# Prologue reordering: memory projections ahead of the input norm, and later loading of the scan constants

A Trainium2 kernel in raw Bass, reviewed for correctness before it was run.

## The reference

~~~python
import jax, jax.numpy as jnp
from jax import lax
import numpy as np
D_MODEL = 1024
BATCH = 1
SEQ = 512
DEPTH = 1
EPS = 1e-6
N_MEM = 256
BRANCH_WIDTH = 512
N_BRANCH = 3
HG_HEADS = 4
HG_DK = 128
HG_DV = 128
HG_WIDTH = HG_HEADS * HG_DV
HG_CHUNK = 64
SC_WIDTH = BRANCH_WIDTH
SC_KERNEL = 3
MX_HEADS = 4
MX_HD = 128
MX_WIDTH = MX_HEADS * MX_HD
IN_SPLITS = tuple(BRANCH_WIDTH * i for i in range(1, 10))
IN_COLS = 9 * BRANCH_WIDTH + N_BRANCH * D_MODEL
PEER_HEADS = 8
PEER_NKEYS = 128
PEER_N = PEER_NKEYS * PEER_NKEYS
PEER_DQ = 256
PEER_TOPK = 16
PEER_TOKEN_BLOCK = 128
kernel_name = "hybrid_hgrn2_shortconv_memattn_peer_encoder"
def rms_norm(x, g):
    xf = x.astype(jnp.float32)
    y = xf * lax.rsqrt(jnp.mean(xf * xf, axis=-1, keepdims=True) + EPS)
    return (y * g.astype(jnp.float32)).astype(x.dtype)
def hgrn2_chunk_scan(q, k, v, log_f):
    B, S, H, _ = q.shape
    C = HG_CHUNK
    n = S // C
    to_chunks = lambda t: t.reshape(B, n, C, H, t.shape[-1]).transpose(0, 3, 1, 2, 4)
    q, k, v, log_f = map(to_chunks, (q, k, v, log_f))
    G = jnp.cumsum(log_f, axis=3)
    G_ref = G[:, :, :, C // 2 - 1:C // 2, :]
    q_r = q * jnp.exp(G - G_ref)
    k_r = k * jnp.exp(G_ref - G)
    scores = jnp.einsum('bhncd,bhnsd->bhncs', q_r, k_r)
    mask = jnp.tril(jnp.ones((C, C), dtype=bool))
    intra = jnp.einsum('bhncs,bhnse->bhnce', jnp.where(mask, scores, 0.0), v)
    G_last = G[:, :, :, -1:, :]
    dS = jnp.einsum('bhncd,bhnce->bhnde', k * jnp.exp(G_last - G), v)
    decay = jnp.exp(G_last[:, :, :, 0, :])
    def step(S_prev, inp):
        dS_c, dec_c = inp
        return dec_c[..., None] * S_prev + dS_c, S_prev
    S0 = jnp.zeros((B, H, q.shape[-1], v.shape[-1]), jnp.float32)
    _, S_start = lax.scan(step, S0, (jnp.moveaxis(dS, 2, 0), jnp.moveaxis(decay, 2, 0)))
    S_start = jnp.moveaxis(S_start, 0, 2)
    inter = jnp.einsum('bhncd,bhnde->bhnce', q * jnp.exp(G), S_start)
    o = intra + inter
    return o.transpose(0, 2, 3, 1, 4).reshape(B, S, H, v.shape[-1])
def hgrn2_direction(q, v, z, lb, reverse):
    B, S = z.shape[:2]
    zf = z.astype(jnp.float32)
    log_f = jnp.log(lb + (1.0 - lb) * jax.nn.sigmoid(zf))
    k = (1.0 - lb) * jax.nn.sigmoid(-zf)
    heads = lambda t: t.reshape(B, S, HG_HEADS, HG_DK)
    args = (heads(q), heads(k), v.reshape(B, S, HG_HEADS, HG_DV), heads(log_f))
    if reverse:
        args = tuple(jnp.flip(t, axis=1) for t in args)
    o = hgrn2_chunk_scan(*args)
    return jnp.flip(o, axis=1) if reverse else o
def token_mixers(h, mem, w_in, lb, hg_norm_g, sc_conv_w, mem_norm_g, w_mem_kv, w_branch, w_out):
    B, S, _ = h.shape
    proj = h @ w_in
    hq, hi, hf_fwd, hf_bwd, hg, sb, sc, sh, mq, gates = jnp.split(proj, IN_SPLITS, axis=-1)
    q = jax.nn.silu(hq.astype(jnp.float32))
    v = hi.astype(jnp.float32)
    o = hgrn2_direction(q, v, hf_fwd, lb[0], False) + hgrn2_direction(q, v, hf_bwd, lb[1], True)
    o = o * lax.rsqrt(jnp.mean(o * o, axis=-1, keepdims=True) + EPS)
    y_hg = (o.reshape(B, S, HG_WIDTH) * hg_norm_g.astype(jnp.float32)
            * jax.nn.silu(hg.astype(jnp.float32))).astype(h.dtype)
    u = sc * sh
    conv = lax.conv_general_dilated(u, sc_conv_w[:, None, :], window_strides=(1,), padding='SAME',
                                    dimension_numbers=('NWC', 'WIO', 'NWC'),
                                    feature_group_count=SC_WIDTH)
    y_sc = sb * conv
    m = rms_norm(mem, mem_norm_g)
    mk, mv = jnp.split(m @ w_mem_kv, 2, axis=-1)
    qh = mq.reshape(B, S, MX_HEADS, MX_HD)
    kh = mk.reshape(B, N_MEM, MX_HEADS, MX_HD)
    vh = mv.reshape(B, N_MEM, MX_HEADS, MX_HD)
    logits = jnp.einsum('bshd,bmhd->bhsm', qh, kh).astype(jnp.float32) * (MX_HD ** -0.5)
    p = jax.nn.softmax(logits, axis=-1).astype(h.dtype)
    y_mx = jnp.einsum('bhsm,bmhd->bshd', p, vh).reshape(B, S, MX_WIDTH)
    branches = jnp.stack([y_hg, y_sc, y_mx], axis=2)
    projected = jnp.einsum('bsnc,ncd->bsnd', branches, w_branch)
    gate = jax.nn.sigmoid(gates.reshape(B, S, N_BRANCH, D_MODEL))
    merged = jnp.sum(gate * projected, axis=2)
    return merged @ w_out
def peer(h, w_q, sub_keys, u, v):
    B, S, D = h.shape
    T = B * S
    hf = h.reshape(T, D)
    q = (hf @ w_q).reshape(T, PEER_HEADS, 2, PEER_DQ // 2).astype(jnp.float32)
    s = jnp.einsum('thpd,hpkd->thpk', q, sub_keys.astype(jnp.float32))
    top_s, top_i = lax.top_k(s, PEER_TOPK)
    cand_s = (top_s[:, :, 0, :, None] + top_s[:, :, 1, None, :]).reshape(T, PEER_HEADS, -1)
    cand_i = (top_i[:, :, 0, :, None] * PEER_NKEYS + top_i[:, :, 1, None, :]).reshape(T, PEER_HEADS, -1)
    best_s, best_pos = lax.top_k(cand_s, PEER_TOPK)
    expert_idx = jnp.take_along_axis(cand_i, best_pos, axis=-1)
    gate = jax.nn.softmax(best_s, axis=-1).astype(h.dtype)
    nb = T // PEER_TOKEN_BLOCK
    def block(args):
        xb, idxb, gb = args
        ub = jnp.take(u, idxb, axis=0)
        act = jax.nn.gelu(jnp.einsum('td,thkd->thk', xb, ub), approximate=False)
        vb = jnp.take(v, idxb, axis=0)
        return jnp.einsum('thk,thkd->td', gb * act, vb)
    out = lax.map(block, (hf.reshape(nb, PEER_TOKEN_BLOCK, D),
                          expert_idx.reshape(nb, PEER_TOKEN_BLOCK, PEER_HEADS, PEER_TOPK),
                          gate.reshape(nb, PEER_TOKEN_BLOCK, PEER_HEADS, PEER_TOPK)))
    return out.reshape(B, S, D)
def setup_inputs(seed: int = 0) -> dict:
    key = jax.random.key(seed)
    ks = jax.random.split(key, 20)
    f32 = jnp.float32
    nrm = lambda k, shape, scale: jax.random.normal(k, shape, f32) * scale
    gain = lambda k, shape: 1.0 + 0.05 * jax.random.normal(k, shape, f32)
    return {
        "x": nrm(ks[0], (BATCH, SEQ, D_MODEL), 1.0),
        "mem": nrm(ks[1], (BATCH, N_MEM, D_MODEL), 1.0),
        "norm_mix_g": gain(ks[2], (DEPTH, D_MODEL)),
        "w_in": nrm(ks[3], (DEPTH, D_MODEL, IN_COLS), D_MODEL ** -0.5),
        "hg_lb": nrm(ks[4], (DEPTH + 1, 2, HG_WIDTH), 0.1),
        "hg_norm_g": gain(ks[5], (DEPTH, HG_WIDTH)),
        "sc_conv_w": nrm(ks[6], (DEPTH, SC_KERNEL, SC_WIDTH), SC_KERNEL ** -0.5),
        "mem_norm_g": gain(ks[7], (DEPTH, D_MODEL)),
        "w_mem_kv": nrm(ks[8], (DEPTH, D_MODEL, 2 * MX_WIDTH), D_MODEL ** -0.5),
        "w_branch": nrm(ks[9], (DEPTH, N_BRANCH, BRANCH_WIDTH, D_MODEL), BRANCH_WIDTH ** -0.5),
        "w_out": nrm(ks[10], (DEPTH, D_MODEL, D_MODEL), D_MODEL ** -0.5),
        "norm_ffn_g": gain(ks[11], (DEPTH, D_MODEL)),
        "peer_w_q": nrm(ks[12], (DEPTH, D_MODEL, PEER_HEADS * PEER_DQ), D_MODEL ** -0.5),
        "peer_sub_keys": nrm(ks[13], (DEPTH, PEER_HEADS, 2, PEER_NKEYS, PEER_DQ // 2), (PEER_DQ // 2) ** -0.5),
        "peer_u": nrm(ks[14], (DEPTH, PEER_N, D_MODEL), D_MODEL ** -0.5),
        "peer_v": nrm(ks[15], (DEPTH, PEER_N, D_MODEL), D_MODEL ** -0.5),
        "final_norm_g": gain(ks[16], (D_MODEL,)),
    }
def reference(x, mem, norm_mix_g, w_in, hg_lb, hg_norm_g, sc_conv_w, mem_norm_g, w_mem_kv,
              w_branch, w_out, norm_ffn_g, peer_w_q, peer_sub_keys, peer_u, peer_v, final_norm_g):
    lb_table = jnp.cumsum(jax.nn.softmax(hg_lb.astype(jnp.float32), axis=0), axis=0)
    for l in range(DEPTH):
        h = rms_norm(x, norm_mix_g[l])
        x = x + token_mixers(h, mem, w_in[l], lb_table[l], hg_norm_g[l], sc_conv_w[l],
                             mem_norm_g[l], w_mem_kv[l], w_branch[l], w_out[l])
        h = rms_norm(x, norm_ffn_g[l])
        x = x + peer(h, peer_w_q[l], peer_sub_keys[l], peer_u[l], peer_v[l])
    return rms_norm(x, final_norm_g)
_drawn_inputs = setup_inputs
def setup_inputs(seed=0):
    import zlib
    import numpy as np
    out = dict(_drawn_inputs(seed))
    spreads = {}
    factors = {'hg_lb': 8.0,
     'hg_norm_g': 4.009,
     'mem_norm_g': 8.0,
     'norm_ffn_g': 8.0,
     'peer_w_q': 4.457,
     'peer_sub_keys': 4.439,
     'peer_u': 4.87,
     'peer_v': 4.419}
    for name, (base, spread) in spreads.items():
        noise = np.random.default_rng([zlib.crc32(name.encode()), seed]).standard_normal(out[name].shape)
        drawn = base * np.exp(spread * noise) if base else spread * noise
        out[name] = __import__('jax').numpy.asarray(drawn.astype(out[name].dtype))
    for name, factor in factors.items():
        out[name] = (out[name] * factor).astype(out[name].dtype)
    return out
~~~

## The kernel before

This version passed the check below.

Parts that the change does not touch are left out, as marked.

~~~python
from contextlib import ExitStack
import numpy as np
import concourse.bass as bass
from concourse import mybir
F32 = mybir.dt.float32
U32 = mybir.dt.uint32
BF16 = mybir.dt.bfloat16
ALU = mybir.AluOpType
ACT = mybir.ActivationFunctionType
AX_X = mybir.AxisListType.X
P = 128
T = 512
D = 1024
KD = D // P
NT = T // P
HALF = 256
TPH = HALF // P
HALVES = T // HALF
NMEM = 256
H = 4
CH = 64
NCH = T // CH
BW = 512
BC = BW // P
EPS = 1e-6
NEG = -3.0e38
HP = 16
PH = 8
NK = 128
TOP = 16
SLOTS = PH * TOP
RING = 6
GROUP = 2
QH = 4
HQ = PH // QH
SHARE = {"best": 5.0, "look": 4.0, "conv": 2.6, "mq": 2.6, "branch": 3.8, "logits": 2.0, "values": 2.0, "hg": 4.0,
         "wout": 2.6, "ffn": 2.0, "turn": 1.5, "query": 2.6, "keys": 1.0}
FIRST_END = (24, 48, 72)
MORE_END = (24, 48, 72)
WSLOTS = 4
WCOLS = 256
CAND_ROWS = ((0, 1, 16), (1, 1, 8), (2, 1, 5), (3, 1, 4), (4, 4, 3), (8, 8, 1))
NCAND = sum(ni * nj for _, ni, nj in CAND_ROWS)
COL_Q, COL_V, COL_F, COL_B, COL_HG, COL_SB, COL_SC, COL_SH, COL_MQ, COL_GATE = (BW * i for i in range(10))
C_ID, C_ONE, C_IOTA = 0, 128, 256
C_N = C_IOTA + NCAND
S_MF, S_MB, S_KEEP = 0, 128, 256
S_N = S_KEEP + T
V_MIX, V_MEM, V_LB, V_HG, V_CONV = 0, 8, 16, 32, 36
V_N = 48
BRANCH_ORDER = (1, 2, 0)
def constants():
    c, m = np.zeros((P, C_N), np.float32), np.zeros((P, S_N), np.float32)
    c[:, C_ID:C_ID + P] = np.eye(P)
    c[:, C_ONE:C_ONE + P] = 1.0
    s, t = np.arange(P)[:, None], np.arange(P)[None, :]
    same = s // CH == t // CH
    m[:, S_MF:S_MF + P] = same & (s <= t)
    m[:, S_MB:S_MB + P] = same & (s >= t)
    m[:, S_KEEP:S_KEEP + T] = np.arange(T) % CH != 0
    c[:, C_IOTA:] = np.arange(NCAND)
    return c, m
def plan():
    steps = [("norm_mem",), ("norm_in",)]
    steps += [("kv", b) for b in range(4)]
    steps += [("z", d, b) for d in range(2) for b in range(2)]
    steps += [("q", b) for b in range(2)] + [("v", b) for b in range(2)]
    def mixers(f):
        conv = [("conv", f, ch // 2, ch % 2, w) for ch in range(BC) for w in "ChB"]
        mq = [("mq", f, h // 2, h % 2) for h in range(H)]
        att = [(k, f, *h) for h in range(H) for k, h in (("logits", (h,)), ("hg", (h // 2, h % 2)), ("values", (h,)))]
        br = {n: [("branch", f, n, b, c) for b in range(4) for c in range(2)] for n in range(3)}
        return conv, mq, att, br
    def tail(f):
        return [("wout", f, b, t) for b in range(4) for t in range(TPH)] + [("ffn", f)], \
            [("turn", f, t) for t in range(TPH)]
    def scores(f, g):
        return [s for b in (2 * g, 2 * g + 1) for s in (("query", f, b, 0), ("query", f, b, 1), ("keys", f, b))]
    def topk(t, g):
        return [("best", t, g), ("look", t, g)]
    conv, mq, att, br = mixers(0)
    side = conv + mq + br[1]
    for s in [("logf",)] + [s for h in range(H) for s in (("elem", h, 0), ("elem", h, 1), *["side"] * 4, ("intra", h, 0),
# ... lines 84 to 92 left out
    def mixed(main, other, every):
        out, other = [], list(other)
        for i, s in enumerate(main):
            out.append(s)
            if (i + 1) % every == 0 and other:
                out.append(other.pop(0))
        return out + other
# ... lines 100 to 108 left out
    def gather(n):
        nonlocal slot
        while n > 0:
# ... lines 112 to 117 left out
            if k + m == SLOTS:
                steps.append(("drain", t))
                if t + 1 < NT:
                    steps.append(("open", t + 1))
                    pending.append(("last", t))
                else:
                    steps.append(("last", t))
    def spread(todo, until):
# ... lines 126 to 201 left out
def build(nc, a, out):
# ... lines 203 to 220 left out
    with ExitStack() as ctx:
        def sb(name, shape, dt=F32):
            return ctx.enter_context(nc.sbuf_tensor(name, shape, dt))
        def sem(name):
            return ctx.enter_context(nc.semaphore(name))
# ... lines 226 to 234 left out
        W = sb("W", [P, WSLOTS, KD * WCOLS])
# ... lines 236 to 240 left out
        score = ys[:, :].rearrange("p (t k) -> p t k", t=TPH)
        mx = sb("mx", [P, KD * HALF])
        merged = mx[:, :].rearrange("p (k t) -> p k t", k=KD)
        mqT = y[2]
        prob = ys[:, 3 * BC * HALF:3 * BC * HALF + 512].rearrange("p (t m) -> p t m", t=TPH)
        probT = ys[:, 3 * BC * HALF + 512:4096].rearrange("p (m t) -> p m t", m=2)
        WIN = HALF + 1
# ... lines 248 to 257 left out
        AR = RING * 2 * D + NT * D + TPH * D + 3 * HP * TOP + 2 * PH * NCAND + 3 * SLOTS + TOP * NCAND + 2 * NT * SLOTS
# ... lines 259 to 265 left out
        sgn = cut(2 * H * T).rearrange("p (d h t) -> p d h t", d=2, h=H)
        sqx = arena[:, 0:KD * T].rearrange("p (k t) -> p k t", k=KD)
        memT = arena[:, KD * T:KD * T + KD * NMEM].rearrange("p (k t) -> p k t", k=KD)
        sqm = arena[:, KD * T + KD * NMEM:KD * T + 2 * KD * NMEM].rearrange("p (k t) -> p k t", k=KD)
        qT = cut(H * T).rearrange("p (h t) -> p h t", h=H)
        v = cut(NT * BW).rearrange("p (t e) -> p t e", t=NT)
        cumG, dref, expn, dlast = ([cut(T) for _ in range(2)] for _ in range(4))
        kdn = [cut(NT * 2 * P).rearrange("p (j i d) -> p j i d", j=NT, i=2) for _ in range(2)]
        PT = [cut(NT * P) for _ in range(2)]
        state = [cut(NCH * P).rearrange("p (n e) -> p n e", n=NCH) for _ in range(2)]
        decay = [cut(NCH) for _ in range(2)]
        hcst = cut(S_N)
        at[0] = 0
        ring = cut(RING * 2 * D).rearrange("p (s n) -> p s n", s=RING)
        h2 = cut(NT * D).rearrange("p (t n) -> p t n", t=NT)
        x2 = cut(TPH * D).rearrange("p (t n) -> p t n", t=TPH)
        tv, tif = (cut(HP * TOP).rearrange("p (s k) -> p s k", s=HP) for _ in range(2))
        ti = cut(HP * TOP).bitcast(U32).rearrange("p (s k) -> p s k", s=HP)
        cs, ci = (cut(PH * NCAND).rearrange("p (h c) -> p h c", h=PH) for _ in range(2))
        bs, posf = (cut(SLOTS).rearrange("p (h k) -> p h k", h=PH) for _ in range(2))
        pos = cut(SLOTS).bitcast(U32).rearrange("p (h k) -> p h k", h=PH)
        eq = cut(TOP * NCAND).rearrange("p (k c) -> p k c", k=TOP)
        gate = cut(NT * SLOTS).rearrange("p (t s) -> p t s", t=NT)
        idx = cut(NT * SLOTS).bitcast(U32).rearrange("p (t s) -> p t s", t=NT)
        banks = [ctx.enter_context(nc.psum_tensor(f"bank{i}", [P, 512], F32)) for i in range(6)]
        wide = ctx.enter_context(nc.psum_tensor("wide", [P, 1024], F32))
        bankA, bankB = banks[0:2], banks[2:4]
        tp, scb = banks[4], banks[5]
        x_in, c_in, mem_in, late_in = sem("x_in"), sem("c_in"), sem("mem_in"), sem("late_in")
        w_in = [sem(f"w_in{i}") for i in range(WSLOTS)]
        A_full, A_free = sem("A_full"), sem("A_free")
        B_full, B_free = sem("B_full"), sem("B_free")
        v_ord, a_ord = sem("v_ord"), sem("a_ord")
        sq_done, root, eps_done, lb_exp = sem("sq_done"), sem("root"), sem("eps_done"), sem("lb_exp")
        h_done, m_done = sem("h_done"), sem("m_done")
        lb_done = sem("lb_done")
        zero_done = sem("zero_done")
        logf_done = sem("logf_done")
        dsub, exps, prods = sem("dsub"), sem("exps"), sem("prods")
        kd_turned, kd_copied = sem("kd_turned"), sem("kd_copied")
        sc_made, sc_masked = sem("sc_made"), sem("sc_masked")
        ds_made, st_done = sem("ds_made"), sem("st_done")
        o_made, o_kept = sem("o_made"), sem("o_kept")
        y1_done = sem("y1_done")
        lg_made, mx_done, pexp, pnorm = sem("lg_made"), sem("mx_done"), sem("pexp"), sem("pnorm")
        p_turned, pT_done, pv_made, y2_done = sem("p_turned"), sem("pT_done"), sem("pv_made"), sem("y2_done")
        osq_done, y0_done = sem("osq_done"), sem("y0_done")
        x_nat, opened = sem("x_nat"), sem("opened")
        ssq_done, h2_done = sem("ssq_done"), sem("h2_done")
        gd_done, ge_done, idx_done, gate_done = sem("gd_done"), sem("ge_done"), sem("idx_done"), sem("gate_done")
        landed = [sem(f"landed{i}") for i in range(RING)]
        staged, seen = sem("staged"), sem("seen")
        dot, gel, wgt, dia, used = sem("dot"), sem("gel"), sem("wgt"), sem("dia"), sem("used")
        drained, fsq, fdone, out_done = sem("drained"), sem("fsq"), sem("fdone"), sem("out_done")
        top1_done, lb_diff = sem("top1_done"), sem("lb_diff")
        last_before_hg = {}
        for f in range(HALVES):
            before = steps[:steps.index(("hg", f, 0, 0))]
            last_before_hg[f] = [key for s in before for r, key in chunks_of(s) if r == "B"][-1]
        full = {"A": A_full, "B": B_full}
        free = {"A": A_free, "B": B_free}
        def n_of(r, key):
            return place[r][key] + 1
        def bank_of(r, key):
            return (bankA if r == "A" else bankB)[place[r][key] % 2]
        def wblock(step, i):
            b = block_of[step, i]
            kc = blocks[b][2] // P
            return W[:, b % WSLOTS, 0:kc * WCOLS].rearrange("p (k n) -> p k n", k=kc)
        def window(f):
            return (0, 0 + HALF + 1, 1) if f == 0 else (HALF - 1, HALF + 1, 0)
        src = {"in": a["w_in"], "kv": a["w_kv"], "br": a["w_br"], "out": a["w_out"], "pq": a["w_pq"]}
        xn = a["x"].rearrange("(t p) n -> t p n", p=P)
        outn = out.rearrange("b (t p) n -> (b t) p n", p=P)
        def land_count(g):
            return 16 * (g // RING + 1)
        block = ctx.enter_context(nc.Block())
        @block.sync
        def _(sp):
            sp.dma_start(memT, a["memT"].rearrange("(k p) t -> p k t", p=P)).then_inc(mem_in, 16)
            sp.dma_start(cst[:, :], a["cst"]).then_inc(c_in, 16)
            sp.dma_start(vec[:, :], a["vec"]).then_inc(c_in, 16)
            xT_v = a["xT"].rearrange("(k p) t -> p k t", p=P)
            for i in range(4):
                sp.dma_start(hT[:, 2 * i:2 * i + 2, :], xT_v[:, 2 * i:2 * i + 2, :]).then_inc(x_in, 16)
            sp.dma_start(hcst, a["hcst"]).then_inc(c_in, 16)
            xload_at = {block_of[("wout", f, 0, 0), 0]: f for f in range(HALVES)}
            for b, (name, r0, rows, c0, cols) in enumerate(blocks):
                if b >= WSLOTS:
                    r, key = block_end[b - WSLOTS]
                    sp.wait_ge(full[r], n_of(r, key))
                kc = rows // P
                sp.dma_start(W[:, b % WSLOTS, 0:kc * cols].rearrange("p (k n) -> p k n", k=kc),
                             src[name][r0:r0 + rows, c0:c0 + cols].rearrange("(k p) n -> p k n", p=P))\
                  .then_inc(w_in[b % WSLOTS], 16)
                if b == 5:
                    sp.dma_start(keys[:, :], a["keys"]).then_inc(late_in, 16)
                    sp.dma_start(g_ffn[:, :], a["g_ffn"]).then_inc(late_in, 16)
                    sp.dma_start(g_fin[:, :], a["g_fin"]).then_inc(late_in, 16)
                if b in xload_at:
                    f = xload_at[b]
                    if f == 0:
                        sp.wait_ge(o_kept, H)
                    else:
                        sp.wait_ge(opened, TPH * f)
                        sp.wait_ge(h2_done, TPH * f)
                    for t in range(TPH):
                        sp.dma_start(x2[:, t, :], xn[TPH * f + t]).then_inc(x_nat, 16)
            sp.wait_ge(out_done, 16 * NT)
        @block.gpsimd
        def _(pool):
            def issue(t, k, s, it):
                g = t * SLOTS + k
                pool.wait_ge(used, it * RING + (g + 1))
                col = idx[:, t, bass.ds(it * RING + k, 1)] if not isinstance(it, int) else idx[:, t, k:k + 1]
                nc.gpsimd.tensor_copy(stage[:, s, :], col).then_inc(staged, 1)
                pool.wait_ge(staged, it * RING + (g + 1))
# ... lines 383 to 396 left out
        def _(pe):
            mm = nc.tensor.matmul
            def open_piece(r, key):
                n = n_of(r, key)
                if n > 2:
                    pe.wait_ge(free[r], n - 2)
                return bank_of(r, key)
            def need_weights(step, i):
                b = block_of[step, i]
                pe.wait_ge(w_in[b % WSLOTS], 16 * (b // WSLOTS + 1))
                return wblock(step, i)
            def project(r, key, outp, lhs, rhs, kc=KD):
                for k in range(kc):
                    last = mm(outp, lhs(k), rhs(k), start=(k == 0), stop=(k == kc - 1))
                last.then_inc(full[r], 1)
            def products(t, k, s, it):
                g = t * SLOTS + k
                pe.wait_ge(dia, it * RING + (g + 1))
                for c in range(2):
                    last = mm(wide[:, 512 * c:512 * c + 512], diag[:, s, :], ring[:, s, D + 512 * c:D + 512 * c + 512],
                              start=False, stop=False, skip_group_check=True)
                last.then_inc(used, 1)
            for step in tensor_order(steps):
                kind = step[0]
                pieces = chunks_of(step)
                if kind in ("norm_in", "norm_mem"):
                    bank = open_piece(*pieces[0])
                    sq, n, c0 = (sqx, T, KD) if kind == "norm_in" else (sqm, NMEM, 0)
                    pe.wait_ge(c_in, 48)
                    for k in range(KD):
                        pe.wait_ge(sq_done, c0 + k + 1)
                        last = mm(bank[:, 0:n], ones, sq[:, k, :], start=(k == 0), stop=(k == KD - 1))
                    last.then_inc(A_full, 1)
                elif kind == "kv":
                    b = step[1]
                    w = need_weights(step, 0)
                    pe.wait_ge(m_done, KD)
                    for c in range(2):
                        r, key = pieces[c]
                        bank = open_piece(r, key)
                        if b < 2:
                            project(r, key, bank[:, 0:NMEM], lambda k: w[:, k, c * P:c * P + P], lambda k: memT[:, k, :])
                        else:
                            project(r, key, bank[:, 0:WCOLS], lambda k: memT[:, k, c * P:c * P + P], lambda k: w[:, k, :])
                elif kind in ("z", "q"):
                    w = need_weights(step, 0)
                    pe.wait_ge(h_done, KD)
                    for c in range(2):
                        r, key = pieces[c]
                        bank = open_piece(r, key)
                        project(r, key, bank[:, :], lambda k: w[:, k, c * P:c * P + P], lambda k: hT[:, k, :])
                elif kind == "v":
                    w = need_weights(step, 0)
                    for t in range(NT):
                        r, key = pieces[t]
                        bank = open_piece(r, key)
                        project(r, key, bank[:, 0:WCOLS], lambda k: hT[:, k, t * P:t * P + P], lambda k: w[:, k, :])
                elif kind == "conv":
                    _, f, b, c, which = step
                    t0, n = window(f)[:2] if which != "B" else (f * HALF, HALF)
                    w = need_weights(step, 0)
                    r, key = pieces[0]
                    bank = open_piece(r, key)
                    project(r, key, bank[:, 0:n], lambda k: w[:, k, c * P:c * P + P], lambda k: hT[:, k, t0:t0 + n])
                elif kind == "mq":
                    _, f, b, c = step
# ... lines 463 to 465 left out
                    project(r, key, bank[:, 0:HALF], lambda k: w[:, k, c * P:c * P + P],
                            lambda k: hT[:, k, f * HALF:(f + 1) * HALF])
                elif kind == "branch":
                    _, f, n, b, c = step
# ... lines 470 to 473 left out
                    project(r, key, bank[:, 0:HALF], lambda k: wg[:, k, c * P:c * P + P],
                            lambda k: hT[:, k, f * HALF:(f + 1) * HALF])
                    r, key = pieces[1]
                    bank = open_piece(r, key)
# ... lines 478 to 532 left out
                elif kind == "logits":
                    _, f, h = step
                    u = H * f + h
                    pe.wait_ge(A_free, n_of("A", ("mq", f, h // 2, h % 2)))
                    if u >= 1:
                        pe.wait_ge(pexp, TPH * u)
# ... lines 539 to 561 left out
                elif kind == "wout":
                    _, f, b, t = step
                    w = need_weights(step, 0)
                    pe.wait_ge(B_free, n_of("B", ("branch", f, BRANCH_ORDER[-1], 3, 1, "br")))
                    r, key = pieces[0]
                    bank = open_piece(r, key)
# ... lines 568 to 577 left out
                elif kind == "query":
                    _, f, b, c = step
                    w = need_weights(step, 0)
                    pe.wait_ge(A_free, n_of("A", ("turn", f, TPH - 1, 1)))
                    r, key = pieces[0]
                    bank = open_piece(r, key)
                    project(r, key, bank[:, 0:HALF], lambda k: w[:, k, c * P:c * P + P], lambda k: merged[:, k, :])
                elif kind == "keys":
                    _, f, b = step
                    pe.wait_ge(late_in, 48)
                    for c, (r, key) in enumerate(pieces):
                        hp = 2 * b + c
                        bank = open_piece(r, key)
                        pe.wait_ge(A_free, n_of("A", ("query", f, b, c)))
                        for t in range(TPH):
                            last = mm(bank[:, t * P:t * P + P], qpT[:, c, t * P:t * P + P], keys[:, hp * NK:hp * NK + NK],
                                      start=True, stop=True)
                        last.then_inc(A_full, 1)
                elif kind == "open":
                    t = step[1]
                    if t == 0:
                        pe.wait_ge(st_done, 2 * H)
                        pe.sem_inc(used, RING)
                    else:
                        pe.wait_ge(drained, t)
                    pe.wait_ge(B_free, n_of("B", ("wout", t // TPH, 3, TPH - 1)))
                    for c in range(2):
                        last = mm(wide[:, 512 * c:512 * c + 512], ident, x2[:, t % TPH, 512 * c:512 * c + 512],
                                  start=True, stop=False, skip_group_check=True)
                    last.then_inc(opened, 1)
                elif kind == "gather":
                    _, t, k, n = step
                    whole = n // RING
                    if whole > 1:
                        with pe.Fori(0, whole) as it:
                            for s in range(RING):
                                products(t, k + s, (t * SLOTS + k + s) % RING, it)
                    else:
                        whole = 0
                    for i in range(whole * RING, n):
                        products(t, k + i, (t * SLOTS + k + i) % RING, 0)
        @block.scalar
        def _(act):
# ... lines 621 to 626 left out
            def turn_in(r, key):
                act.wait_ge(full[r], n_of(r, key))
                return bank_of(r, key)
            def gather_body(t, k, n, it):
                g = t * SLOTS + k
                for c in range(0, n, GROUP):
                    m = min(GROUP, n - c)
                    act.wait_ge(dot, it * RING + (g + c + m))
                    s = (g + c) % RING
                    af(acts[:, 1, s:s + m], acts[:, 0, s:s + m], ACT.Gelu).then_inc(gel, 1)
                    act.wait_ge(gel, it * (RING // GROUP) + (g + c) // GROUP + 1)
                    for i in range(c, c + m):
                        s = (g + i) % RING
                        col = gate[:, t, k + i:k + i + 1] if isinstance(it, int) else gate[:, t, bass.ds(it * RING + (k + i), 1)]
                        af(acts[:, 2, s:s + 1], acts[:, 1, s:s + 1], ACT.Copy, scale=col).then_inc(wgt, 1)
                    act.wait_ge(wgt, it * RING + (g + c + m))
                    for i in range(c, c + m):
                        s = (g + i) % RING
                        af(diag[:, s, :], ident, ACT.Copy, scale=acts[:, 2, s:s + 1]).then_inc(dia, 1)
            for step in steps:
                kind = step[0]
                pieces = chunks_of(step)
                if kind in ("norm_in", "norm_mem"):
                    raw, sq, n, there, done_, full_in = (hT, sqx, T, h_done, 64, x_in) if kind == "norm_in" else \
                        (memT, sqm, NMEM, m_done, 16, mem_in)
                    act.wait_ge(full_in, done_)
                    for k in range(KD):
                        af(sq[:, k, :], raw[:, k, :], ACT.Square).then_inc(sq_done, 1)
                    act.wait_ge(eps_done, 1)
                    bank = turn_in(*pieces[0])
                    af(bank[:, 0:n], bank[:, 0:n], ACT.Sqrt, scale=1.0 / D, bias=eps[:, :]).then_inc(root, 1)
                    act.wait_ge(there, KD)
                    act.sem_inc(A_free, 1)
                    if kind == "norm_in":
                        act.wait_ge(lb_diff, 2)
                        af(lbs[:, 0:2, :], lbs[:, 0:2, :], ACT.Exp).then_inc(lb_exp, 1)
                elif kind == "kv":
                    for c in range(2):
                        bank = turn_in(*pieces[c])
                        b = step[1]
                        dst = mkT[:, 2 * b + c, :] if b < 2 else mv[:, c, (b - 2) * WCOLS:(b - 1) * WCOLS]
                        af(dst, bank[:, 0:NMEM], ACT.Copy).then_inc(A_free, 1)
                elif kind == "z":
                    _, d, b = step
                    for c in range(2):
                        h = 2 * b + c
                        bank = turn_in(*pieces[c])
                        af(sig[:, d, h, :], bank[:, :], ACT.Sigmoid)
                        af(sgn[:, d, h, :], bank[:, :], ACT.Sigmoid, scale=-1.0).then_inc(A_free, 1)
                elif kind == "q":
                    for c in range(2):
                        bank = turn_in(*pieces[c])
                        af(qT[:, 2 * step[1] + c, :], bank[:, :], ACT.Silu).then_inc(A_free, 1)
                elif kind == "v":
                    for t in range(NT):
                        bank = turn_in(*pieces[t])
                        af(v[:, t, step[1] * WCOLS:(step[1] + 1) * WCOLS], bank[:, 0:WCOLS], ACT.Copy).then_inc(A_free, 1)
                elif kind == "logf":
                    act.wait_ge(lb_done, 1)
                    act.wait_ge(A_free, n_of("A", ("z", 1, 1, 1)))
                    for h in range(H):
                        for d in range(2):
# ... lines 689 to 700 left out
                elif kind == "intra":
# ... lines 702 to 705 left out
                    for i in range(2):
                        rows = slice(CH * i, CH * i + CH)
                        last = af(kdn[d][rows, :, i, :], tp[rows, :].rearrange("p (j e) -> p j e", j=NT), ACT.Copy)
                    last.then_inc(kd_copied, 1)
                elif kind == "o":
                    h = step[1]
                    act.wait_ge(o_made, h + 1)
                    af(oT[:, h, :], tp[:, :], ACT.Copy).then_inc(o_kept, 1)
                elif kind == "conv" and step[4] == "C":
                    _, f, b, c, _ = step
                    n = window(f)[1]
# ... lines 717 to 747 left out
                elif kind == "branch":
# ... lines 749 to 751 left out
                    if len(before) == 2:
                        act.wait_ge(B_free, n_of("B", before[0]))
                    if n != BRANCH_ORDER[0]:
                        act.wait_ge(y0_done, H * (f + 1))
                    af(gsb[:, c, :], bank[:, 0:HALF], ACT.Sigmoid).then_inc(A_free, 1)
                elif kind == "hg":
                    _, f, b, c = step
                    h = 2 * b + c
                    act.wait_ge(o_kept, H)
                    act.wait_ge(B_free, n_of("B", last_before_hg[f]))
                    if f * H + h >= 2:
                        act.wait_ge(y0_done, f * H + h - 1)
                    af(tmp[:, c, :], oT[:, h, f * HALF:(f + 1) * HALF], ACT.Square).then_inc(osq_done, 1)
                    bank = turn_in(*pieces[0])
                    af(csb[:, c, 0:HALF], bank[:, 0:HALF], ACT.Silu).then_inc(A_free, 1)
                    bank = turn_in(*pieces[1])
                    af(gsb[:, c, :], bank[:, 0:HALF], ACT.Sqrt, scale=1.0 / P, bias=eps[:, :]).then_inc(A_free, 1)
                elif kind == "ffn":
                    f = step[1]
                    for t in range(TPH):
                        act.wait_ge(B_free, n_of("B", ("wout", f, 3, TPH - 1)))
                        then_wait(af(junk[:, :], x2[:, t, :], ACT.Square, accum_out=tiny[:, 8 + t:9 + t]))
                        af(tiny[:, 10 + t:11 + t], tiny[:, 8 + t:9 + t], ACT.Sqrt, scale=1.0 / D,
                           bias=eps[:, :]).then_inc(ssq_done, 1)
# ... lines 776 to 781 left out
                elif kind == "query":
                    _, f, b, c = step
                    bank = turn_in(*pieces[0])
                    if b or f:
                        act.wait_ge(A_full, n_of("A", ("keys", f, b - 1, c) if b else ("keys", f - 1, HP // 2 - 1, c)))
                    af(qpT[:, c, :], bank[:, 0:HALF], ACT.Copy).then_inc(A_free, 1)
                elif kind == "keys":
                    _, f, b = step
                    for c, (r, key) in enumerate(pieces):
                        hp = 2 * b + c
                        bank = turn_in(r, key)
# ... lines 793 to 799 left out
                elif kind == "gather":
# ... lines 801 to 803 left out
                    if whole > 1:
                        with act.Fori(0, whole) as it:
                            gather_body(t, k, RING, it)
                    else:
                        whole = 0
                    if n > whole * RING:
                        gather_body(t, k + whole * RING, n - whole * RING, 0)
                elif kind == "last":
                    t = step[1]
                    act.wait_ge(drained, t + 1)
                    then_wait(af(junk[:, :], h2[:, t, :], ACT.Square, accum_out=tiny[:, 16:17]))
                    af(tiny[:, 17:18], tiny[:, 16:17], ACT.Sqrt, scale=1.0 / D, bias=eps[:, :]).then_inc(fsq, 1)
                    act.wait_ge(fdone, t + 1)
# ... lines 817 to 819 left out
        def _(dve):
# ... lines 821 to 826 left out
                dve.wait_ge(v_ord, done[0])
            def link(ins):
                tick(ins)
                settle()
            def turn_in(r, key):
                dve.wait_ge(full[r], n_of(r, key))
                return bank_of(r, key)
            def dots(t, k, n, it):
                for i in range(n):
                    g = t * SLOTS + k + i
                    s = g % RING
                    dve.wait_ge(landed[s], it * 16 + land_count(g))
                    ve.tensor_tensor_reduce(ring[:, s, 0:D], ring[:, s, 0:D], h2[:, t, :], 1.0, 0.0, ALU.mult, ALU.add,
                                            acts[:, 0, s:s + 1]).then_inc(dot, 1)
            for step in steps:
                kind = step[0]
                pieces = chunks_of(step)
                if kind == "norm_mem":
                    dve.wait_ge(c_in, 48)
                    l0, l1 = vec[:, V_LB:V_LB + 8], vec[:, V_LB + 8:V_LB + 16]
                    ve.memset(eps[:, :], EPS).then_inc(eps_done, 1)
                    link(ve.tensor_tensor(lbs[:, 2, :], l0, l1, ALU.max))
                    ve.tensor_tensor(lbs[:, 0, :], l0, lbs[:, 2, :], ALU.subtract).then_inc(lb_diff, 1)
                    ve.tensor_tensor(lbs[:, 1, :], l1, lbs[:, 2, :], ALU.subtract).then_inc(lb_diff, 1)
                if kind in ("norm_in", "norm_mem"):
                    src_t, n, g0, dn = (hT, T, V_MIX, h_done) if kind == "norm_in" else (memT, NMEM, V_MEM, m_done)
                    r, key = pieces[0]
                    bank = turn_in(r, key)
                    dve.wait_ge(root, n_of(r, key))
                    link(ve.reciprocal(bank[:, 0:n], bank[:, 0:n]))
                    for k in range(KD):
                        last = ve.scalar_tensor_tensor(out=src_t[:, k, :], in0=src_t[:, k, :], scalar=vec[:, g0 + k:g0 + k + 1],
                                                       in1=bank[:, 0:n], op0=ALU.mult, op1=ALU.mult)
                        last.then_inc(dn, 1)
                elif kind == "kv" and step[1] == 0:
                    dve.wait_ge(lb_exp, 1)
                    link(ve.tensor_tensor(lbs[:, 2, :], lbs[:, 0, :], lbs[:, 1, :], ALU.add))
                    link(ve.reciprocal(lbs[:, 2, :], lbs[:, 2, :]))
                    link(ve.tensor_tensor(lbs[:, 0, :], lbs[:, 0, :], lbs[:, 2, :], ALU.mult))
                    ve.tensor_scalar(lbs[:, 1, :], lbs[:, 0, :], -1.0, 1.0, ALU.mult, ALU.add).then_inc(lb_done, 1)
                    for d in range(2):
                        tick(ve.memset(PT[d][:, :], 0.0))
                    for d in range(2):
                        ve.memset(kdn[d][:, :, :, :], 0.0).then_inc(zero_done, 1)
                    ve.memset(ub[:, :, :], 0.0).then_inc(zero_done, 1)
                elif kind == "elem":
                    _, h, d = step
                    u = 2 * h + d
                    dve.wait_ge(logf_done, u + 1)
                    dve.wait_ge(A_free, n_of("A", ("q", 1, 1)))
                    if h >= 1:
                        dve.wait_ge(o_made, h)
                    lf = sig[:, d, h, :]
                    G = cumG[d]
                    if d == 0:
                        link(ve.tensor_tensor_scan(G[:, :], hcst[:, S_KEEP:S_KEEP + T], lf, 0.0, ALU.mult, ALU.add))
                    else:
                        link(ve.tensor_tensor_scan(G[:, ::-1], hcst[:, S_KEEP:S_KEEP + T], lf[:, ::-1], 0.0, ALU.mult, ALU.add))
                    mid, end = (CH // 2 - 1, CH - 1) if d == 0 else (CH // 2, 0)
                    Gc = G[:, :].rearrange("p (n c) -> p n c", c=CH)
                    ve.tensor_tensor(dref[d][:, :].rearrange("p (n c) -> p n c", c=CH), Gc,
# ... lines 888 to 903 left out
                elif kind == "intra":
# ... lines 905 to 907 left out
                    settle()
                    m = hcst[:, (S_MF, S_MB)[d]:(S_MF, S_MB)[d] + P].bitcast(U32)
                    ve.copy_predicated(PT[d][:, :].rearrange("p (j t) -> p j t", j=NT),
                                       m.unsqueeze(1).to_broadcast([P, NT, P]),
                                       scb[:, :].rearrange("p (j t) -> p j t", j=NT)).then_inc(sc_masked, 1)
                    dve.wait_ge(ds_made, u + 1)
                    seq = list(range(NCH)) if d == 0 else list(range(NCH - 1, -1, -1))
                    st = state[d]
                    for i in range(NCH - 1):
# ... lines 917 to 927 left out
                elif kind == "conv" and step[4] == "h":
# ... lines 929 to 931 left out
                    bank = turn_in(*pieces[0])
                    dve.wait_ge(A_free, n_of("A", (*step[:4], "C")))
                    dve.wait_ge(zero_done, 3)
                    if f == 1 and b == 0:
                        link(ve.memset(ub[:, c, HALF + 1:HALF + 2], 0.0))
                    ve.tensor_tensor(ub[:, c, c0:c0 + n], csb[:, c, 0:n], bank[:, 0:n], ALU.mult).then_inc(B_free, 1)
                    dve.wait_ge(B_free, n_of(*pieces[0]))
                    w = [vec[:, V_CONV + 4 * j + ch:V_CONV + 4 * j + ch + 1] for j in range(3)]
                    yc = y[1][:, ch, :]
# ... lines 941 to 952 left out
                elif kind == "logits":
# ... lines 954 to 962 left out
                    for t in range(TPH):
                        ins = ve.tensor_scalar(prob[:, t, :], prob[:, t, :], tiny[:, 6 + t:7 + t], None, ALU.mult)
                        tick(ins) if t == 0 else ins.then_inc(pnorm, 1)
                elif kind == "branch":
                    _, f, n, b, c = step
                    dc = 2 * b + c
                    dve.wait_ge(A_free, n_of(*pieces[0]))
                    bank = turn_in(*pieces[1])
                    if n == BRANCH_ORDER[0]:
# ... lines 972 to 975 left out
                elif kind == "hg":
                    _, f, b, c = step
                    h = 2 * b + c
                    dve.wait_ge(A_free, n_of(*pieces[1]))
                    link(ve.reciprocal(gsb[:, c, :], gsb[:, c, :]))
                    link(ve.scalar_tensor_tensor(out=gsb[:, c, :], in0=oT[:, h, f * HALF:(f + 1) * HALF],
# ... lines 982 to 984 left out
                elif kind == "wout":
# ... lines 986 to 988 left out
                    cols = slice(b * WCOLS, (b + 1) * WCOLS)
                    ve.tensor_tensor(x2[:, t, cols], x2[:, t, cols], bank[:, 0:WCOLS], ALU.add).then_inc(B_free, 1)
                elif kind == "ffn":
                    f = step[1]
# ... lines 993 to 998 left out
                elif kind == "best":
                    _, t, g = step
                    f, tl = t // TPH, t % TPH
                    dve.wait_ge(A_free, n_of("A", ("keys", f, 2 * g + 1, 1)))
                    hps = range(2 * HQ * g, 2 * HQ * (g + 1))
                    hs = range(HQ * g, HQ * (g + 1))
# ... lines 1005 to 1081 left out
def kernel(**inp):
    import numpy as _np
    import concourse.bacc as _bacc
    from concourse.bass_utils import run_bass_kernel_spmd as _run
    def cols(v_):
        return _np.asarray(v_).reshape(-1, P).T
    g = {k: _np.asarray(v_) for k, v_ in inp.items()}
# ... lines 1089 to 1100 left out
    args = {k: nc.dram_tensor(f"in_{k}", v_.shape, F32, kind="ExternalInput").ap() for k, v_ in arrays.items()}
    out = nc.dram_tensor("out_y", (1, T, D), F32, kind="ExternalOutput").ap()
# ... lines 1103 to 1106 left out
~~~

## The change

The change shortens the start of the kernel. The first weight block is queued ahead of the four `xT` loads, and the scan masks `hcst` move behind weight block 5 on their own semaphore, `hc_in`. The input squares become a separate `square_in` step on the scalar engine. The tensor engine can then run `kv` 0 and 1 while the input norm is still being prepared, and the vector engine's lower-bound arithmetic and clears move to the `z` step.

~~~diff
--- before.py
+++ after.py
@@ -60,10 +60,9 @@
     m[:, S_KEEP:S_KEEP + T] = np.arange(T) % CH != 0
     c[:, C_IOTA:] = np.arange(NCAND)
     return c, m
 def plan():
-    steps = [("norm_mem",), ("norm_in",)]
-    steps += [("kv", b) for b in range(4)]
+    steps = [("norm_mem",), ("square_in",), ("kv", 0), ("kv", 1), ("norm_in",), ("kv", 2), ("kv", 3)]
     steps += [("z", d, b) for d in range(2) for b in range(2)]
     steps += [("q", b) for b in range(2)] + [("v", b) for b in range(2)]
     def mixers(f):
         conv = [("conv", f, ch // 2, ch % 2, w) for ch in range(BC) for w in "ChB"]
@@ -291,8 +290,9 @@
         wide = ctx.enter_context(nc.psum_tensor("wide", [P, 1024], F32))
         bankA, bankB = banks[0:2], banks[2:4]
         tp, scb = banks[4], banks[5]
         x_in, c_in, mem_in, late_in = sem("x_in"), sem("c_in"), sem("mem_in"), sem("late_in")
+        hc_in = sem("hc_in")
         w_in = [sem(f"w_in{i}") for i in range(WSLOTS)]
         A_full, A_free = sem("A_full"), sem("A_free")
         B_full, B_free = sem("B_full"), sem("B_free")
         v_ord, a_ord = sem("v_ord"), sem("a_ord")
@@ -341,25 +341,29 @@
             return 16 * (g // RING + 1)
         block = ctx.enter_context(nc.Block())
         @block.sync
         def _(sp):
-            sp.dma_start(memT, a["memT"].rearrange("(k p) t -> p k t", p=P)).then_inc(mem_in, 16)
-            sp.dma_start(cst[:, :], a["cst"]).then_inc(c_in, 16)
-            sp.dma_start(vec[:, :], a["vec"]).then_inc(c_in, 16)
-            xT_v = a["xT"].rearrange("(k p) t -> p k t", p=P)
-            for i in range(4):
-                sp.dma_start(hT[:, 2 * i:2 * i + 2, :], xT_v[:, 2 * i:2 * i + 2, :]).then_inc(x_in, 16)
-            sp.dma_start(hcst, a["hcst"]).then_inc(c_in, 16)
-            xload_at = {block_of[("wout", f, 0, 0), 0]: f for f in range(HALVES)}
-            for b, (name, r0, rows, c0, cols) in enumerate(blocks):
-                if b >= WSLOTS:
-                    r, key = block_end[b - WSLOTS]
-                    sp.wait_ge(full[r], n_of(r, key))
+            def load_block(b):
+                name, r0, rows, c0, cols = blocks[b]
                 kc = rows // P
                 sp.dma_start(W[:, b % WSLOTS, 0:kc * cols].rearrange("p (k n) -> p k n", k=kc),
                              src[name][r0:r0 + rows, c0:c0 + cols].rearrange("(k p) n -> p k n", p=P))\
                   .then_inc(w_in[b % WSLOTS], 16)
+            sp.dma_start(memT, a["memT"].rearrange("(k p) t -> p k t", p=P)).then_inc(mem_in, 16)
+            sp.dma_start(cst[:, :], a["cst"]).then_inc(c_in, 16)
+            sp.dma_start(vec[:, :], a["vec"]).then_inc(c_in, 16)
+            load_block(0)
+            xT_v = a["xT"].rearrange("(k p) t -> p k t", p=P)
+            for i in range(4):
+                sp.dma_start(hT[:, 2 * i:2 * i + 2, :], xT_v[:, 2 * i:2 * i + 2, :]).then_inc(x_in, 16)
+            xload_at = {block_of[("wout", f, 0, 0), 0]: f for f in range(HALVES)}
+            for b in range(1, len(blocks)):
+                if b >= WSLOTS:
+                    r, key = block_end[b - WSLOTS]
+                    sp.wait_ge(full[r], n_of(r, key))
+                load_block(b)
                 if b == 5:
+                    sp.dma_start(hcst, a["hcst"]).then_inc(hc_in, 16)
                     sp.dma_start(keys[:, :], a["keys"]).then_inc(late_in, 16)
                     sp.dma_start(g_ffn[:, :], a["g_ffn"]).then_inc(late_in, 16)
                     sp.dma_start(g_fin[:, :], a["g_fin"]).then_inc(late_in, 16)
                 if b in xload_at:
@@ -421,9 +425,9 @@
                 pieces = chunks_of(step)
                 if kind in ("norm_in", "norm_mem"):
                     bank = open_piece(*pieces[0])
                     sq, n, c0 = (sqx, T, KD) if kind == "norm_in" else (sqm, NMEM, 0)
-                    pe.wait_ge(c_in, 48)
+                    pe.wait_ge(c_in, 32)
                     for k in range(KD):
                         pe.wait_ge(sq_done, c0 + k + 1)
                         last = mm(bank[:, 0:n], ones, sq[:, k, :], start=(k == 0), stop=(k == KD - 1))
                     last.then_inc(A_full, 1)
@@ -646,21 +650,25 @@
             for step in steps:
                 kind = step[0]
                 pieces = chunks_of(step)
                 if kind in ("norm_in", "norm_mem"):
-                    raw, sq, n, there, done_, full_in = (hT, sqx, T, h_done, 64, x_in) if kind == "norm_in" else \
-                        (memT, sqm, NMEM, m_done, 16, mem_in)
-                    act.wait_ge(full_in, done_)
-                    for k in range(KD):
-                        af(sq[:, k, :], raw[:, k, :], ACT.Square).then_inc(sq_done, 1)
+                    n, there = (T, h_done) if kind == "norm_in" else (NMEM, m_done)
+                    if kind == "norm_mem":
+                        act.wait_ge(mem_in, 16)
+                        for k in range(KD):
+                            af(sqm[:, k, :], memT[:, k, :], ACT.Square).then_inc(sq_done, 1)
                     act.wait_ge(eps_done, 1)
                     bank = turn_in(*pieces[0])
                     af(bank[:, 0:n], bank[:, 0:n], ACT.Sqrt, scale=1.0 / D, bias=eps[:, :]).then_inc(root, 1)
                     act.wait_ge(there, KD)
                     act.sem_inc(A_free, 1)
                     if kind == "norm_in":
                         act.wait_ge(lb_diff, 2)
                         af(lbs[:, 0:2, :], lbs[:, 0:2, :], ACT.Exp).then_inc(lb_exp, 1)
+                elif kind == "square_in":
+                    act.wait_ge(x_in, 64)
+                    for k in range(KD):
+                        af(sqx[:, k, :], hT[:, k, :], ACT.Square).then_inc(sq_done, 1)
                 elif kind == "kv":
                     for c in range(2):
                         bank = turn_in(*pieces[c])
                         b = step[1]
@@ -841,9 +849,9 @@
             for step in steps:
                 kind = step[0]
                 pieces = chunks_of(step)
                 if kind == "norm_mem":
-                    dve.wait_ge(c_in, 48)
+                    dve.wait_ge(c_in, 32)
                     l0, l1 = vec[:, V_LB:V_LB + 8], vec[:, V_LB + 8:V_LB + 16]
                     ve.memset(eps[:, :], EPS).then_inc(eps_done, 1)
                     link(ve.tensor_tensor(lbs[:, 2, :], l0, l1, ALU.max))
                     ve.tensor_tensor(lbs[:, 0, :], l0, lbs[:, 2, :], ALU.subtract).then_inc(lb_diff, 1)
@@ -851,15 +859,16 @@
                 if kind in ("norm_in", "norm_mem"):
                     src_t, n, g0, dn = (hT, T, V_MIX, h_done) if kind == "norm_in" else (memT, NMEM, V_MEM, m_done)
                     r, key = pieces[0]
                     bank = turn_in(r, key)
-                    dve.wait_ge(root, n_of(r, key))
+                    dve.wait_ge(root, 1 + (kind == "norm_in"))
                     link(ve.reciprocal(bank[:, 0:n], bank[:, 0:n]))
                     for k in range(KD):
                         last = ve.scalar_tensor_tensor(out=src_t[:, k, :], in0=src_t[:, k, :], scalar=vec[:, g0 + k:g0 + k + 1],
                                                        in1=bank[:, 0:n], op0=ALU.mult, op1=ALU.mult)
                         last.then_inc(dn, 1)
-                elif kind == "kv" and step[1] == 0:
+                elif step == ("z", 0, 0):
+                    dve.wait_ge(hc_in, 16)
                     dve.wait_ge(lb_exp, 1)
                     link(ve.tensor_tensor(lbs[:, 2, :], lbs[:, 0, :], lbs[:, 1, :], ALU.add))
                     link(ve.reciprocal(lbs[:, 2, :], lbs[:, 2, :]))
                     link(ve.tensor_tensor(lbs[:, 0, :], lbs[:, 0, :], lbs[:, 2, :], ALU.mult))
~~~

## The check

The check is the build for the chip, then a run in the instruction-level simulator with its race detector on. The run must end, and the outputs must be finite and agree with the reference within bounds. The ways it can end:

A. it passes
B. a data race: two accesses to the same memory (SBUF, PSUM or DRAM) that nothing orders, a PSUM bank conflict among them
C. a semaphore race: a wait that different increments can meet, or an increment or clear that is not ordered with a wait and can change what the wait sees
D. deadlock or hang: instructions wait on each other for ever, whether the build finds the cycle, the simulator stops, or the run times out
E. NaN or inf turns up in an output or on the way
F. wrong values: finite, but they differ from the reference by more than the check allows
G. a read of memory that was never written or still holds another tile's data, or an access out of bounds
H. the build refuses the kernel: no space, an operand or instruction that the hardware rules do not allow, or a check of the builder such as low-precision accumulation
I. the chip stops the program with an error

## The review, before the run

**Ring A order.** The pieces now run `norm_mem` 0, `kv0` 1 and 2, `kv1` 3 and 4, `norm_in` 5, `kv2` 6 and 7, `kv3` 8 and 9.
- `norm_in` has n=6 and lands in `bankA[1]`. `pe.wait_ge(free[r], n - 2)` waits for `A_free` ≥ 4, which is the copy of `kv1` c0, the previous user of that bank.
- `kv2` c0 waits for 5 (`kv1` c1, bank 0). `kv2` c1 waits for 6, which is `norm_in`'s own release, given only after `act.wait_ge(there, KD)`.
- No PSUM bank is reopened while the vector engine still multiplies from it. `start=(k == 0)` overwrites the old `kv` contents.

**Mixed increments of `A_free`.** This is the place that deserves the least trust. The copies of `kv1` increment on completion (4 and 5), and then the sequencer does `act.sem_inc(A_free, 1)` (6).
- If 6 could overtake 5, `kv2` c0 would open bank 0 too early.
- It cannot. The `sem_inc` follows `h_done` ≥ 8, which follows `root` ≥ 2, which is the completion of the Sqrt. That Sqrt is queued behind both copies in the same FIFO engine.

**`root`.** It is raised once per norm. `n_of` would now give 6 for `norm_in` and hang. The new `1 + (kind == "norm_in")` gives 1 and 2, which matches.

**`sq_done`.** `norm_mem` raises it to 8 and `square_in` to 16. The tensor engine waits for `c0 + k + 1` with `c0 = KD`, so 9 to 16. The scalar engine issues `square_in` before the `kv` copies, so nothing is circular.

**`c_in`.** Only `cst` and `vec` increment it now, 32 in all. Both visible waits ask for 32, the full total, so no partial sum of two DMAs can satisfy them.

**`hcst` and `hc_in`.** One DMA gives 16. The vector engine waits for it at `("z", 0, 0)`, before any `elem` scan or `intra` mask.
- The DMA is issued after block 5, which waits for `block_end[1]`, the last piece of `kv1` (`A_full` ≥ 5). `kv1` needs `m_done`, weights and scalar copies, and nothing from the vector engine's `z` branch. There is no cycle.
- `hcst` sits at about 21520 to 22288. `sqx`, `memT` and `sqm` occupy 0 to 8192, so the late load hits nothing live.
- It overlaps `gate` and `idx` (21280 to 22304). The `x2` load, which comes before both are written, still waits for `o_kept`, which follows the last mask read through `sc_masked` and the output matmuls.

**Lower bounds and clears.** The `z` branch waits for `lb_exp`, raised by the scalar engine in `norm_in`, which has already passed. `lb_done` and `zero_done` are still produced before `logf`, `intra` and `conv` need them. The vector engine has no visible other `z` handler for the new `elif` to shadow.

**`hT`.** The scalar engine reads it after `x_in` ≥ 64. The vector engine overwrites it only after `root` 2, which follows the squares and the tensor engine's reads of `sqx`.

**Arena reuse.** `sig` replaces `sqx` and `sgn` replaces `memT` only after `A_full` of later tensor work. Both reuses stay ordered by tensor program order.

**Weights.** `load_block(0)` is issued once and the loop starts at 1. Slot reuse still waits for `block_end[b - WSLOTS]`, and the `w_in` counts are unchanged. `xload_at` concerns only late blocks.

**Unseen code.** `chunks_of` and `tensor_order` must tolerate `square_in`. `chunks_of` is already called on piece-free kinds such as `logf` and `elem`, so an empty default is likely. A leftover wait for `c_in` 48 in omitted lines would hang, but none is visible.

Numerics, shapes and dtypes are untouched.

Chances: A 0.88, B 0.03, C 0.02, D 0.03, E 0.005, F 0.01, G 0.01, H 0.01, I 0.005.

Forecast: A

## The result

The version passed the check.

## Which parts matter

Each of these was run through the same check:

- the change without its part at lines 650 to 654 (from `raw, sq, n, there, done_, full_in = (hT, sqx, T, h_done, 64, x_in) if `) of the kernel before: failed with a data race ("RaceCondition: Single-core race (core 0) / WRITE(arena) without proper synchronization with prior op READ(arena) which is PE instruction #41, but this WRITE is only synchronized with PE instructions through #40. / Prior Instruction I-2162 :  PE Matmult wait:S[sq_done]>=9 out=[dt.float32@bank1_set:[[512, 128], [1, 512]]] in=[dt.float32@arena_set:[[22304, 128], [1, 512]], dt.float32@cst_set+128:[[309, 128], [1, 128]]] start_tensor_calc=True stop_tensor_calc=False tile_size=(128, 128) tile_position=(0, 0) ")

## Why

The run shows that this version passes. One trial with a part left out decides the `sqx` question. The rest is argued from code.

**`sqx` has one writing pass.** `square_in` writes each `sqx[:, k, :]` and raises `sq_done`. After the eight increments of `norm_mem`, it takes the count from 8 to 16. The tensor engine waits `pe.wait_ge(sq_done, c0 + k + 1)` with `c0 = KD`, so matmul k reads only after its own square. `norm_in` on the scalar engine no longer squares anything.

The trial restored the old lines, so `norm_in` squared `hT` a second time. The tensor engine's waits were already met by `square_in`, and nothing made the second writes wait for its reads.

The report fits a count: 8 matmuls for `norm_mem`, 16 for `kv` 0 and 16 for `kv` 1 make 40. Number 41 is then the first `norm_in` matmul, which matches `wait:S[sq_done]>=9`. The scalar engine had last followed the tensor engine through the final `kv` 1 piece, hence "only synchronized with PE instructions through #40". Both passes would write the same squares, since `hT` is scaled only after `root` reaches 2. The report is about ordering, not values.

**Bank 1 around `norm_in`.** On ring A, `norm_in` is piece 6. It waits for `A_free` ≥ 4, the copy of piece 4 out of the same bank; the report's `bank1_set` agrees. Piece 8, the second of `kv` 2, reuses that bank after `A_free` ≥ 6.

That sixth increment is `act.sem_inc(A_free, 1)`. The Trainium skill, "PSUM — Partial Sum Buffer", says a sequencer-only increment does not signal that earlier engine work has completed. `act.wait_ge(there, KD)` makes it safe, because `h_done` reaches 8 only when the vector engine has finished reading the bank. Dropping that wait would let `kv` 2 overwrite the reciprocals (not run).

**`root`.** It is raised once per norm, to 1 and 2. `dve.wait_ge(root, 1 + (kind == "norm_in"))` matches that. The old `n_of(r, key)` would now ask for 6, which is never reached (not run).

**`c_in` and `hc_in`.** Two DMAs remain on `c_in`, and both visible waits ask for 32. A wait left at 48 would never be met (not run).

The `hcst` load stands after block 5 in the sync engine's order, behind the end of block 1's use. If, as the step order suggests, block 1 belongs to `kv` 1, that needs `m_done` from the vector engine's `norm_mem`. The vector engine waits for `hc_in` only at `("z", 0, 0)`, later in its own order, so there is no cycle. A wait for `hc_in` in `norm_mem`, ahead of its `m_done` increments, would close one (not run).

**Arena placement.** The cuts that begin with `sig`, counted from 0, put `hcst` at 21520 to 22288. The norm buffers end at 8192, so the late load touches none of them.

**Not settled.** The other parts of the change were not removed one at a time. Their necessity is read from the code. `chunks_of`, `tensor_order` and the block list are partly left out; the pass shows only that they accept the new order.

## On a chip

The pass says nothing about how much time the reordering saves, since no timing is shown. It also leaves open how the `Sqrt`, `Exp` and `Sigmoid` results on a chip compare with the simulator's; the Trainium skill, "ScalarE: Activation LUTs", gives these as table fits with error budgets, a loose one for `Sqrt`.

## The review in hindsight

The forecast was right. The step that mattered most is "`norm_mem` raises it to 8 and `square_in` to 16. The tensor engine waits for `c0 + k + 1` with `c0 = KD`, so 9 to 16." The trial that squares twice shows that the detector reports a write of `sqx` that nothing orders after those reads.

The step checked totals against waits but did not state that `norm_in` must no longer write `sqx`. Checking that the waits are met would not expose that slip, because waits for 9 to 16 are also met when the total rises to 24.

The place given least trust, the mixed `A_free` increments, was closed correctly with real piece numbers. The bank number in the trial's report agrees with them.

The arena paragraph is thin. It pairs `sig` with `sqx` and `sgn` with `memT` but omits `sqm`, at 6144 to 8192, which `sgn` also covers. That reuse did no harm.

## What to carry to other kernels

When work is split out of a step and moved earlier, check that the old place no longer does it. A consumer waiting with "at least" is satisfied by the first pass, so a leftover second pass may write the buffer with nothing ordering it after the reads; the trial here failed in just that way. So check what orders each write after the earlier reads, not only whether the counts are reached. Before taking an increment from the sequencer as a release, check that what stands before it covers the completion of every access to the released memory, on whichever engine.
